# A change to a kernel

A Trainium2 kernel in raw Bass. Each change is traced through the code before it is run; then its result is given, and at the end why.

## The inputs

From the reference program:

~~~python
D_MODEL = 1024
BATCH = 1
SEQ = 256
DEPTH = 2
HEAD_DIM = 64
RET_HEADS = 4
FOX_HEADS = 4
RWKV_HEADS = 4
RET_W = RET_HEADS * HEAD_DIM
FOX_W = FOX_HEADS * HEAD_DIM
RWKV_W = RWKV_HEADS * HEAD_DIM
RET_CHUNK = 128
FOX_BLOCK = 128
ROPE_BASE = 10000.0
DECAY_LORA = 64
AAA_LORA = 64
GATE_LORA = 128
N_BRANCH = 3
D_FF = -(-(8 * D_MODEL) // (3 * 256)) * 256
NORM_EPS = 1e-6
RET_GN_EPS = 1e-5
RWKV_GN_EPS = 64e-5
RET_COLS = 4 * RET_W
FOX_COLS = 3 * FOX_W + FOX_HEADS
RWKV_COLS = 3 * RWKV_W + DECAY_LORA + AAA_LORA + GATE_LORA
GATE_COLS = N_BRANCH * D_MODEL
IN_COLS = RET_COLS + FOX_COLS + RWKV_COLS + GATE_COLS
GRID_W = 64
NQ_A = 4
NKV_A = 2
NQ_B = 4
NKV_B = 2
NH_C = 4
NQ_D = 4
NKV_D = 2
DIFF_DIM = HEAD_DIM // 2
BRANCH_W = 4 * HEAD_DIM
D_MIX = 4 * BRANCH_W
D_IN = (2 * NQ_A + 2 * NKV_A) * HEAD_DIM + (2 * NQ_B + 2 * NKV_B) * HEAD_DIM + 4 * NH_C * HEAD_DIM + (2 * NQ_D + 2 * NKV_D) * 2 * DIFF_DIM
Q_BLOCK = 128
WINDOW = 128
NA_KH = 8
NA_KW = 16
EPS = 1e-6
def setup_inputs(seed=0):
    out = dict(first_inputs(seed))
    for name, value in second_inputs(seed + 1).items():
        if name != "x":
            out[name + "_2"] = value
    return out
def setup_inputs(seed=0):
    import zlib
    import numpy as np
    out = dict(_drawn_inputs(seed))
    spreads = {}
    factors = {'ret_gn': 5.982,
     'fox_q_norm': 8.0,
     'fox_k_norm': 8.0,
     'rwkv_k_k': 8.0,
     'rwkv_k_a': 5.208,
     'rwkv_gn': 5.814,
     'norm_g_2': 6.055,
     'qn_a_2': 8.0,
     'kn_a_2': 8.0,
     'sink_b_2': 8.0,
     'rpb_c_2': 8.0,
     'lam_k1_2': 2.983,
     'lam_q2_2': 6.989,
     'lam_k2_2': 8.0,
     'subln_d_2': 8.0,
     'final_g_2': 2.783}
    for name, (base, spread) in spreads.items():
        noise = np.random.default_rng([zlib.crc32(name.encode()), seed]).standard_normal(out[name].shape)
        drawn = base * np.exp(spread * noise) if base else spread * noise
        out[name] = __import__('jax').numpy.asarray(drawn.astype(out[name].dtype))
    for name, factor in factors.items():
        out[name] = (out[name] * factor).astype(out[name].dtype)
    return out
~~~

## The kernel

This version passes the check below. Parts that the changes do not touch are left out, as marked.

~~~python
from contextlib import ExitStack
import numpy as np
import concourse.bass as bass
from concourse import mybir
F32 = mybir.dt.float32
F32R = mybir.dt.float32r
ALU = mybir.AluOpType
ACT = mybir.ActivationFunctionType
AX = mybir.AxisListType
P = 128
D = 1024
KT = D // P
S = 256
NT = S // P
DEPTH = 2
HD = 64
NH = 4
W4 = NH * HD
# ... lines 19 to 49 left out
def constant_tables():
# ... lines 51 to 79 left out
    def both(c, s, name):
        for k, a in (("c", c), ("s", s)):
            t[f"rope_{name}_{k}"] = a.reshape(NT, P, HD).transpose(1, 0, 2).reshape(P, NT * HD)
# ... lines 83 to 113 left out
def seen(t, causal):
    return (slice(0, P), slice(P, P + S))[t] if causal else slice(t * S, t * S + S)
def put(ap, at, n):
    dims = [list(d) for d in ap.ap]
    dims.insert(at, [0, n])
    return bass.AP(tensor=ap.tensor, offset=ap.offset, ap=dims)
class Signal:
    def __init__(self, ctx, nc, name, per, step=1, credit=0):
        self.sem = ctx.enter_context(nc.semaphore(name)) if isinstance(name, str) else name
        self.per, self.step, self.credit = per, step, credit
    def after(self, layer, k):
        return self.sem, layer * (self.per * self.step) + (k + self.credit) * self.step
# ... lines 126 to 128 left out
def build(nc, x_in, w_in, w_fox, lora_w, p_all, w_out, w_gate_up, w_down, cols, vec1, mu, w_in2, w_out2,
          vec2, rpb, tables, out):
    with ExitStack() as ctx:
        def sb(name, shape):
            return ctx.enter_context(nc.sbuf_tensor(name, shape, F32))
        def sig(name, per, step=1, credit=0):
            return Signal(ctx, nc, name, per, step, credit)
        bank = [ctx.enter_context(nc.psum_tensor(f"bank{b}", [P, 512], F32)) for b in range(8)]
# ... lines 137 to 140 left out
        arena = sb("arena", [P, 8192])
# ... lines 142 to 144 left out
        yT = sb("yT", [P, 3, 2, S])
# ... lines 146 to 152 left out
        tab, at = {}, 0
# ... lines 154 to 160 left out
        def v2(n):
            return vec[:, VEC2[n][0]:VEC2[n][0] + VEC2[n][1]]
# ... lines 163 to 165 left out
        z2 = arena[:, 0:NT * D_IN2].rearrange("p (t c) -> p t c", t=NT)
# ... lines 167 to 197 left out
        st = small[:, 16:512]
# ... lines 199 to 210 left out
        def goes_on(first, per):
            return Signal(ctx, nc, first.sem, per, first.step, credit=DEPTH * first.per)
# ... lines 213 to 218 left out
        in_hi = sig("in_high_done", 23)
        in_hi2 = goes_on(in_hi, G2)
        in_lo = sig("in_low_done", 23)
# ... lines 222 to 228 left out
        g_full = sig("g_full", 23)
# ... lines 230 to 237 left out
        ret_st = sig("ret_st", 4)
        ret_y = sig("ret_y", 1)
# ... lines 240 to 247 stand in the diff
        fox_ss = sig("fox_ss", 1)
        fox_rstd = sig("fox_rstd", 1)
# ... lines 250 to 254 left out
        class Att:
            def __init__(self, tag, items, branches, first=None):
                self.sc = goes_on(first.sc, items) if first else sig(f"{tag}_scored", items)
                self.mx = goes_on(first.mx, items) if first else sig(f"{tag}_maxed", items)
                self.ex = goes_on(first.ex, items) if first else sig(f"{tag}_exped", items)
# ... lines 260 to 265 stand in the diff
        rs_d = sig("rw_diff", 4)
        rs_u = sig("rw_shifted", 1)
# ... lines 268 to 326 left out
        b_out = goes_on(g_out, G2)
        b_ss = sig("b_ss", 1)
        b_rs = sig("b_rs", 1)
        b_lam = sig("b_lam", 1)
        b_lame = sig("b_act", 2)
# ... lines 332 to 339 stand in the diff
        b_mix = sig("b_mix", 4)
        b_mtp = sig("b_mtp", 4)
        b_mT = sig("b_mT", 4)
# ... lines 343 to 358 left out
        f_qk = carve(5120, 2048)[0].rearrange("p (a h s) -> p a h s", a=2, h=NH)
        a_s = carve(10752, 1024)[0].rearrange("p (b c) -> p b c", b=2)
# ... lines 361 to 366 stand in the diff
        m_tt, m_pr = (carve(b, 512)[0].rearrange("p (s a i c) -> p s a i c", s=2, a=2, i=2) for b in (2048, 3072))
        w_ep, w_em, w_lw = carve(2048, 512, 512, 512)
# ... lines 369 to 384 left out
        w_y, w_c2 = carve(11520, 512, 256)
# ... lines 386 to 392 left out
        def rows_of(half):
            return slice(half * HD, half * HD + HD)
# ... lines 395 to 402 left out
        bias = carve(6656, 2048)[0].rearrange("p (t h s) -> p t h s", t=NT, h=NH)
        b_w = carve(8704, 1024)[0].rearrange("p (b c) -> p b c", b=2)
        b_eg_t = carve(9728, 512)[0]
        b_t2 = carve(10240, 512)[0]
        q_t2 = carve(8704, 768)[0].rearrange("p (t h c) -> p t h c", t=NT, h=6)
        mixT = [arena[:, D_IN2 * NT + b * 512:D_IN2 * NT + (b + 1) * 512].rearrange("p (k s) -> p k s", k=2) for b in range(3)]
# ... lines 409 to 411 left out
        nmax, psum_ = stats[:, 0:40], stats[:, 40:80]
        def rows4(ap):
            return ap.rearrange("p (t c) -> p t c", t=NT)
        def head_pairs(r, first, heads):
            return [r[:, t, first + 2 * i:first + 2 * i + 2, :] for i in range(heads // 2) for t in range(NT)]
# ... lines 417 to 420 left out
        def _(sp):
            sp.dma_start(fresh[:, 0:4], x_in[:, 0:4]).then_inc(x_in_s.sem, 16)
            sp.dma_start(fresh[:, 4:8], x_in[:, 4:8]).then_inc(x_in_b.sem, 16)
            def load(signals, free, s, view, source):
                for f in free:
                    sp.wait_ge(*f)
                sp.dma_start(view, source).then_inc(signals[s].sem, 16)
# ... lines 428 to 431 left out
            for l in range(DEPTH):
                ll = slice(l, l + 1)
                for n in range(len(IN_STARTS)):
                    free = [g_full.after(l, n - 3)] if n >= 4 else [ffn_before(l, n)] if l else []
# ... lines 436 to 463 left out
            for l in range(DEPTH):
                ll = slice(l, l + 1)
                for n in range(G2):
                    if n < 4:
                        free = [ffn_before(DEPTH, n) if l == 0 else b_full.after(l - 1, G2) if n == 0 else wo2.after(l - 1, 1 + SLOT2[G2:].index(n))]
                    else:
                        free = [b_full.after(l, n - 3)]
# ... lines 471 to 484 left out
        def _(pe):
# ... lines 486 to 526 left out
            def fill(l, first, end):
                for n in range(first, end):
                    g, half, k2 = 11 + n // 4, n // 2 % 2, n % 2
                    if n % 4 == 0:
                        pe.wait_ge(*in_lo.after(l, g + 1))
                        pe.wait_ge(*g_out.after(l, 10 if g == 12 else g - 3))
                    for k in range(4 * k2, 4 * k2 + 4):
                        w = [v[:, k, half * P:(half + 1) * P] for v in split_operands(g)]
                        for i, (a, b) in enumerate(passes(w, (h_high[:, k, :], x_low[:, k, :]))):
                            last = mm(bank[g % 4][:, half * 256:(half + 1) * 256], a, b,
                                      start=k == 0 and i == 0, stop=k == KT - 1 and i == 2)
                    if n % 4 == 3:
                        last.then_inc(g_full.sem, 1)
# ... lines 540 to 577 left out
            def y_transposes(l, b, src, ready, k, done, to):
                pe.wait_ge(*ready.after(l, k))
                for c in range(2):
                    for t in range(NT):
                        last = tp(to[:, c * S + t * P:c * S + (t + 1) * P], src[:, t * W4 + c * P:t * W4 + (c + 1) * P], ident)
                last.then_inc(done.sem, 1)
# ... lines 584 to 598 left out
            def attention(l, a, i0, b0, items, comps, v, outputs_free=None, causal=False):
                def scores(*ns):
                    for n in ns:
                        if n >= 2:
                            pe.wait_ge(*a.ex.after(l, i0 + n - 1))
                    for t in range(NT):
                        for n in ns:
                            q, k = items[n]
                            c = seen(t, causal)
                            last = mm(bank[4 + n % 2][:, c], q[:, t * P:(t + 1) * P], k[:, 0:c.stop - c.start], start=True, stop=True)
                            if t == 1:
# ... lines 610 to 616 stand in the diff
                        w = b_w[:, h % 2, :]
                    if h >= 1:
                        pe.wait_ge(*a.pt.after(l, b0 + h))
                    for kt in range(NT):
                        for t in range(kt if causal else 0, NT):
                            c, i = (kt * NT + t - (kt if causal else 0)) * P, seen(t, causal).start + kt * P
                            last = tp(bank[6][:, c:c + P], w[:, i:i + P], ident)
                    last.then_inc(a.tp.sem, 1)
                def values(h):
                    pe.wait_ge(*a.pt.after(l, b0 + h + 1))
                    if h == 0 and outputs_free is not None:
                        pe.wait_ge(*outputs_free)
                    for t in range(NT):
                        o = bank[7][:, (t * NH + h) * HD:(t * NH + h + 1) * HD]
                        end = t if causal else NT - 1
                        for kt in range(end + 1):
                            c = (kt * NT + t - (kt if causal else 0)) * P
# ... lines 634 to 640 stand in the diff
                pe.wait_ge(*norms.spread_out.after(2 * l, 1))
                pe.wait_ge(*f_out.after(l, 1))
# ... lines 643 to 669 left out
            def rw_decay_sums(l):
# ... lines 671 to 674 left out
                for t in range(NT):
                    for i in range(2):
                        c = (t * 2 + i) * 4
                        last = mm(bank[6][:, c:c + 4], w_lw[:, head_cols(t, i, n=P)], tab["sel"], start=True, stop=True)
                last.then_inc(rw_fs.sem, 1)
# ... lines 680 to 686 stand in the diff
                for i in range(2):
                    tp(bank[4][:, i * S:i * S + P], w_x[:, t, 0, 2 * i:2 * i + 2].rearrange("p h c -> p (h c)"), ident)
# ... lines 689 to 694 left out
            def rt_matrices(l, t):
                pe.wait_ge(*rt_T.after(l, 2 * t + 2))
                if t == 0:
                    pe.wait_ge(*y_T.after(l, 2))
# ... lines 699 to 897 left out
            for l in range(DEPTH):
# ... lines 899 to 923 left out
                fill(l, 4, 6)
                scores, weigh, values = attention(
                    l, fox, 0, 0, [(f_qk[0:HD + 2, 0, h, :], f_qk[0:HD + 2, 1, h, :]) for h in range(NH)], 1,
# ... lines 927 to 950 stand in the diff
                    fill(l, n, n + 1)
                    rt_matrices(l, t)
                    fill(l, n + 1, n + 3)
# ... lines 954 to 972 left out
                    else:
# ... lines 974 to 979 left out
                        merge(l, 0, (2,))
# ... lines 981 to 987 stand in the diff
                ffn(l)
            def piece(l, n, blocks=range(KT)):
                if n >= 2 * G2:
# ... lines 991 to 994 left out
                    if n == 2 * G2:
                        pe.wait_ge(*b_out.after(l, G2))
# ... lines 997 to 1017 left out
                if t == 0:
                    pe.wait_ge(*in_lo2.after(l, g + 1))
                    if g >= 4 and g % 2 == 0:
                        pe.wait_ge(*b_out.after(l, g - 2))
# ... lines 1022 to 1027 left out
            def turn(l, base, jobs, ready, nready):
                pe.wait_ge(*ready.after(l, nready))
                for n, pieces in enumerate(jobs):
                    for i, piece in enumerate(pieces):
                        last = tp(bank[4 + n][:, i * P:(i + 1) * P], piece, ident)
                    last.then_inc(b_tp.sem, 1)
            def rows(n, w=HD):
                return slice(n % (P // w) * w, n % (P // w) * w + w)
            shared = [(q_T[rows(n), n // 2, :], k_T[rows(n), 0, :]) for n in range(NH)]
            own = [(q_T[rows(n), n // 2, :], k_T[rows(n), n // 2, :]) for n in range(NH)]
            thin = [(q_T[rows(n, 32), n // 4, :], k_T[rows(n, 32), 0, :]) for n in range(2 * NH)]
            qk_c = z2[:, :, 1536:2048].rearrange("p t (h c) -> p t h c", c=HD)
            for l in range(DEPTH):
                for n in range(10):
                    piece(l, n)
                    if n == 4:
                        sum_squares(2 * DEPTH + l)
# ... lines 1045 to 1113 stand in the diff
                piece(l, 27)
                values(0)
                scores(4, 5)
                weigh(1)
# ... lines 1118 to 1129 left out
                pe.wait_ge(*b_mT.after(l, 4))
# ... lines 1131 to 1138 left out
        def _(act):
            f = nc.scalar.activation
            def norm(e, source, save=None):
                for j in range(4):
# ... lines 1143 to 1148 left out
                    f(squares[:, 2 * j:2 * j + 2, :], source[:, 2 * j:2 * j + 2, :], ACT.Square).then_inc(norms.sq.sem, 1)
                if save is not None:
                    act.dma_start(x_kept, source).then_inc(save.sem, 16)
            def sums(e):
                act.wait_ge(*norms.summed.after(e, 1))
                f(sumsq, bank[4][:, 0:8].rearrange("p (t c) -> p t c", t=NT)[:, :, 0], ACT.Copy).then_inc(norms.sums.sem, 1)
# ... lines 1155 to 1158 left out
            def in_split2(l, n):
                act.wait_ge(*ring_in2[n % 4].after(l, n // 4 + 1))
                f(high2[l][n % 3][:], ring[:, n % 4, :].rearrange("p (k n) -> p k n", k=KT), ACT.Copy).then_inc(in_hi2.sem, 1)
            def in_split(l, n, slots, done):
                act.wait_ge(*slots[n % 4].after(l, n // 4 + 1))
                f(in_high[n % 2][:], ring[:, n % 4, :].rearrange("p (k n) -> p k n", k=KT), ACT.Copy).then_inc(done.sem, 1)
# ... lines 1165 to 1167 left out
            def group(l, g, split=True):
# ... lines 1169 to 1184 left out
                else:
                    m = 2 * GATE_ORDER[g - 11]
                    f(gate[:, m:m + 2, :], b, ACT.Copy).then_inc(g_out.sem, 1)
# ... lines 1188 to 1191 left out
            def gate_tanh(l, i):
                act.wait_ge(*gt_n.after(l, i + 1))
                g_ = gate[:, 16 - 8 * i:24 - 8 * i, :]
                f(g_, g_, ACT.Tanh, scale=0.5).then_inc(gt.sem, 1)
# ... lines 1196 to 1202 stand in the diff
                        if comps == 1:
                            act.wait_ge(*a.tp.after(l, b0 + n - 1))
                        else:
                            act.wait_ge(*mixd.after(l, n // 2))
                    for t in range(NT):
                        i = (i0 + n) * 2 + t
# ... lines 1209 to 1214 stand in the diff
                    w = seen(1, causal).stop
                    f(a_pt[:, h % 2, 0:w], bank[6][:, 0:w], ACT.Copy).then_inc(a.pt.sem, 1)
                return exps, copy
# ... lines 1218 to 1222 left out
            for l in range(DEPTH):
# ... lines 1224 to 1232 left out
                f(rows4(lo)[:, :, 2 * HD:W4], rw[:, :, 3 * W4 + 2 * HD:4 * W4], ACT.Tanh, scale=0.5).then_inc(rl_e.sem, 1)
# ... lines 1234 to 1241 left out
                f(w_lw_a, w_lw_a, ACT.Tanh, scale=0.5).then_inc(rl_ez.sem, 1)
                act.wait_ge(*rl_mm.after(l, 3))
                f(w_g, bank[4][:], ACT.Copy).then_inc(rl_g.sem, 1)
# ... lines 1245 to 1249 left out
                f(w_ex, w_t1, ACT.Exp).then_inc(rw_ex.sem, 1)
                act.wait_ge(*rw_fs.after(l, 1))
                f(w_f3[:, 0:16], bank[6][:, 0:16], ACT.Copy).then_inc(rw_fc.sem, 1)
                act.wait_ge(*rw_fd.after(l, 1))
                f(w_fe, w_fe, ACT.Exp).then_inc(rw_fe.sem, 1)
# ... lines 1255 to 1262 left out
                f(r_eg.rearrange("p (t c) -> p t c", t=NT), rf[:, :, 3 * W4:4 * W4], ACT.Tanh, scale=0.5).then_inc(ret_eg.sem, 1)
                act.drain()
                f(f_sp, f_sp, ACT.Ln, bias=one_col).then_inc(fox_sp.sem, 1)
                group(l, 10)
                group(l, 11)
                for a in range(2):
                    for t in range(NT):
                        act.wait_ge(*fox_tp.after(l, 2 * a + t + 1))
                        f(f_qk[0:HD + 2, a, :, t * P:(t + 1) * P],
                          bank[4 + 2 * a + t][0:HD + 2, :].rearrange("p (h s) -> p h s", h=NH), ACT.Copy)\
                            .then_inc(fox_qk.sem, 1)
                exps, copy = attention(l, fox, 0, 0, 1, lambda n: a_s[:, n % 2, :], causal=True)
                exps(0)
# ... lines 1276 to 1289 stand in the diff
                        f(to, bank[4 + i][:].rearrange("p (a b s) -> p a b s", a=2, b=2), ACT.Copy).then_inc(rt_T.sem, 1)
                    if t == 0:
# ... lines 1292 to 1323 left out
                    for c in range(2):
                        last = f(w_y[rows_of(c), t * W4:(t + 1) * W4], bank[4 + c][rows_of(c), 0:W4], ACT.Copy)
                    last.then_inc(rt_yc.sem, 1)
# ... lines 1327 to 1333 stand in the diff
                        act.wait_ge(*used)
                    f(w_split[part if pair is None else pair][:, 0, :], ring[:, 3 * half + part, :], ACT.Copy).then_inc(w_hi[part].sem, 1)
# ... lines 1336 to 1364 left out
            def pair_out(l, g):
                act.wait_ge(*b_full.after(l, g + 2))
                for t in range(NT):
                    last = f(z2[:, t, g * 256:(g + 2) * 256], bank[(g + t) % 4][:], ACT.Copy, scale=rstd_x[:, t:t + 1])
                last.then_inc(b_out.sem, 2)
            def next_high(l, g):
                act.wait_ge(*b_full.after(l, g + 1))
                in_split2(l, g + 3)
            def turned(l, n, width, scale):
                for i, (to, cols, s_) in enumerate(((q_T, 512, scale), (k_T, width, 1.0))):
                    act.wait_ge(*b_tp.after(l, n + i + 1))
                    f(to[:, 0:cols // S, :], bank[4 + i][:, 0:cols].rearrange("p (h s) -> p h s", s=S), ACT.Copy, scale=s_)\
                        .then_inc(b_qk.sem, 1)
            def gate_sigmoid(l, c0):
                e = b_eg_t.rearrange("p (t c) -> p t c", t=NT)
                f(e, z2[:, :, c0:c0 + W4], ACT.Tanh, scale=0.5).then_inc(b_eg.sem, 1)
            qs = HD ** -0.5
            for l in range(DEPTH):
# ... lines 1383 to 1387 left out
                pair_out(l, 0)
                next_high(l, 2)
                act.wait_ge(*b_lam.after(l, 1))
# ... lines 1391 to 1439 stand in the diff
                copy(3)
                turned(l, 6, 256, 32 ** -0.5)
                act.wait_ge(*b_full.after(l, G2))
                scaled(z2[:, :, (G2 - 1) * 256:G2 * 256], bank[(G2 - 1) % 4][:].rearrange("p (t c) -> p t c", t=2), rstd_x)\
                    .then_inc(b_out.sem, 1)
                fetch_x(l, x_saved2, x_back2)
# ... lines 1446 to 1452 stand in the diff
                if l + 1 < DEPTH:
                    in_split2(l + 1, 0)
                exps(4)
                exps(5)
# ... lines 1457 to 1464 left out
                act.wait_ge(*att.y.after(l, 4))
# ... lines 1466 to 1469 left out
                else:
# ... lines 1471 to 1475 left out
                    f(root[:], bank[4][:, 0:S], ACT.Sqrt, scale=1.0 / D, bias=eps6).then_inc(norms.root.sem, 1)
        @block.vector
        def _(dve):
            tt, ts, cp, red = nc.vector.tensor_tensor, nc.vector.tensor_scalar, nc.vector.tensor_copy, nc.vector.tensor_reduce
            stt, rec = nc.vector.scalar_tensor_tensor, nc.vector.reciprocal
# ... lines 1481 to 1510 left out
            def in_split2(l, n):
                dve.wait_ge(*in_hi2.after(l, n + 1))
                tt(in_low[n % 4][:], ring[:, n % 4, :].rearrange("p (k n) -> p k n", k=KT), high2[l][n % 3][:].bitcast(F32),
                   ALU.subtract).then_inc(in_lo2.sem, 1)
# ... lines 1515 to 1521 left out
            def half_split(l, n, half):
                dve.wait_ge(*in_hi.after(l, n + 1))
                k = slice(4 * half, 4 * half + 4)
                last = tt(in_low[n % 4][:, k, :], ring[:, n % 4, :].rearrange("p (k n) -> p k n", k=KT)[:, k, :],
                          in_high[n % 2][:, k, :].bitcast(F32), ALU.subtract)
                if half:
                    last.then_inc(in_lo.sem, 1)
            def in_split(l, n, high, low):
                dve.wait_ge(*high.after(l, n + 1))
                tt(in_low[n % 4][:], ring[:, n % 4, :].rearrange("p (k n) -> p k n", k=KT), in_high[n % 2][:].bitcast(F32),
                   ALU.subtract).then_inc(low.sem, 1)
# ... lines 1533 to 1549 left out
            def centre(dst, src, n, mean):
                red(mean, src, AX.X, ALU.add)
                fence()
                ts(mean, mean, 1.0 / HD, None, ALU.mult)
                fence()
# ... lines 1555 to 1560 stand in the diff
                    src = bank[4 + n % 2][:]
                    w = seen(1, causal).stop
                    if mask is not None:
                        if n >= 2:
                            dve.wait_ge(*a.ex.after(l, i - 1))
                        shaped = [v if causal else v.rearrange("p (t s) -> p t s", t=NT) for v in (a_s[:, n % 2, 0:w], src[:, 0:w])]
                        tt(*shaped, mask(n), ALU.add)
                        fence()
                        src = a_s[:, n % 2, :]
                    m = nmax[:, 2 * i:2 * i + 2]
                    if causal:
                        for t in range(NT):
                            last = red(m[:, t:t + 1], src[:, seen(t, causal)], AX.X, ALU.max, negate=True)
                        last.then_inc(a.mx.sem, 1)
                    src = src.rearrange("p (t s) -> p t s", t=NT)
                    if not sink and not causal:
                        red(m, src, AX.X, ALU.max, negate=True).then_inc(a.mx.sem, 1)
                    elif sink:
                        red(m, src, AX.X, ALU.max)
                        fence()
                        ts(m, m, v2("sink")[:, n:n + 1], -1.0, ALU.max, ALU.mult).then_inc(a.mx.sem, 1)
                    if comps == 2 and n % 2:
# ... lines 1583 to 1592 stand in the diff
                rec(c, c)
                fence()
                ts(c[:, 2:4], c[:, 2:4], nlam, None, ALU.mult)
# ... lines 1596 to 1605 left out
            def normalise(sums):
                rec(sums, sums)
                fence()
                r = put(sums.rearrange("p (h t) -> p t h", t=NT), 3, HD)
                return tt(a_y.rearrange("p (t h c) -> p t h c", t=NT, h=NH),
                          bank[7][:].rearrange("p (t h c) -> p t h c", t=NT, h=NH), r, ALU.mult)
# ... lines 1612 to 1621 left out
            for l in range(DEPTH):
                fold(2 * l)
                dve.wait_ge(*wf_in.after(l, 1))
                tt(w_f[:], w_f[:], put(gain[:, 2 * l, :], 2, NH), ALU.mult).then_inc(f_gain.sem, 1)
# ... lines 1626 to 1639 left out
                stt(f_sp, fx, -1.0, fx, ALU.mult, ALU.min).then_inc(fox_x.sem, 1)
# ... lines 1641 to 1660 left out
                ts(w8, w8, 1e-24, None, ALU.max).then_inc(rk_ss.sem, 1)
                dve.wait_ge(*rl_e.after(l, 1))
                xg = rows4(lo)[:, :, 2 * HD:W4]
                ts(xg, xg, 0.5, 0.5, ALU.mult, ALU.add).then_inc(rl_s.sem, 1)
# ... lines 1665 to 1673 left out
                for i, (to, n) in enumerate(((w_lw, "w0"), (w_a, "a0"))):
                    dve.wait_ge(*rl_mm.after(l, i + 1))
                    tt(rows4(to), rows4(bank[6 + i][:]), put(v1(n), 1, NT), ALU.add).then_inc(rl_z.sem, 1)
                dve.wait_ge(*rl_ez.after(l, 1))
                ts(w_lw, w_lw, -0.5 * LOG_DECAY, -0.5 * LOG_DECAY, ALU.mult, ALU.add).then_inc(rw_lw.sem, 1)
# ... lines 1679 to 1708 left out
                tt(rows4(w_kt), k_, rows4(w_em), ALU.mult).then_inc(rw_pre.sem, 1)
# ... lines 1710 to 1712 left out
                head_sums(heads(rows4(f_n)), heads(fq), st[:, 0:16].rearrange("p (t h) -> p t h", t=NT)).then_inc(fox_ss.sem, 1)
# ... lines 1714 to 1718 left out
                stt(f_sp, fx, 0.0, f_sp, ALU.min, ALU.subtract).then_inc(fox_lf.sem, 1)
# ... lines 1720 to 1732 left out
                ts(f_ka[:, :, :, HD:HD + 1], c_sum, -1.0, None, ALU.mult).then_inc(fox_aug.sem, 1)
                head_sums(r_y.rearrange("p (g c) -> p g c", c=HD), c8, st[:, 32:40]).then_inc(ret_var.sem, 1)
                in_split(l, 12, in_hi, in_lo)
                in_split(l, 13, in_hi, in_lo)
                def ret_end():
                    dve.wait_ge(*ret_eg.after(l, 1))
                    stt(rows4(r_eg), rows4(r_eg), 1.0, rf[:, :, 3 * W4:4 * W4], ALU.add, ALU.mult)
                    fence()
                    tt(rows4(r_eg), rows4(r_eg), put(v1("ret_gn"), 1, NT), ALU.mult)
                    dve.wait_ge(*ret_rstd.after(l, 1))
# ... lines 1743 to 1752 stand in the diff
                def gate_scale(l, i, half):
                    dve.wait_ge(*g_out.after(l, 15 + 4 * i))
                    g_ = gate[:, 16 - 8 * i + 4 * half:20 - 8 * i + 4 * half, :]
                    last = tt(g_, g_, put(root[:], 1, 4), ALU.mult)
# ... lines 1757 to 1760 left out
                def merged(n):
# ... lines 1762 to 1768 left out
                    if i == 0:
                        stt(g_, g_, 1.0, src, ALU.add, ALU.mult).then_inc(mg_out.sem, 1)
# ... lines 1771 to 1780 left out
                for t in range(NT):
# ... lines 1782 to 1801 left out
                    for v in range(1, LEVELS):
                        kinds = slice(0 if v < LEVELS - 1 else 1, 2)
                        both = [[b[:, 0:S].rearrange("p (a i c) -> p a i c", a=2, i=2)[:, kinds] for b in bank[4 + n:6 + n]] for n in (2, 0)]
# ... lines 1805 to 1870 left out
                    if t == 1:
                        last.then_inc(y_ready.sem, 1)
# ... lines 1873 to 1940 left out
            for l in range(DEPTH):
                in_split2(l, 2)
                fold(2 * DEPTH + l)
                for n in range(3, 5):
                    in_split2(l, n)
                def qk6(c0):
# ... lines 1947 to 1953 stand in the diff
                dve.wait_ge(*b_out.after(l, 2))
                dve.wait_ge(*x_saved2.after(l, 1))
                a12 = st[:, 100:112].rearrange("p (t h) -> p t h", t=NT)
                head_sums(q_t1, qk6(0), a12).then_inc(b_ss.sem, 1)
                dve.wait_ge(*vec2_in.after(l, 1))
                q0, k0 = VEC2["lam_q1"][0], VEC2["lam_k1"][0]
                tt(st[:, 260:324], vec[:, q0:q0 + 64], vec[:, k0:k0 + 64], ALU.mult)
                fence()
                red(st[:, 200:202], st[:, 260:324].rearrange("p (a c) -> p a c", a=2), AX.X, ALU.add).then_inc(b_lam.sem, 1)
# ... lines 1963 to 1966 left out
                for h0, h1, n in ((0, 4, "qn_a"), (4, 6, "kn_a")):
                    tt(q_rot[:, :, h0:h1, :], q_rot[:, :, h0:h1, :], put(put(v2(n), 1, h1 - h0), 1, NT), ALU.mult)
                fence()
# ... lines 1970 to 2009 stand in the diff
                          mixing={5: lambda l: half_split2(l + 1, 0, 1), 7: lambda l: half_split2(l + 1, 1, 1)} if ahead else {})
                silu_gate(l, 4, 3072)
# ... lines 2012 to 2014 left out
                dve.wait_ge(*att.y.after(l, 4))
                y8, t8, o8 = (v.rearrange("p (g c) -> p g c", c=HD) for v in (a_y, b_t2, bank[7][:]))
                dve.wait_ge(*b_lame.after(l, 2))
                red(st[:, 228:236], t8, AX.X, ALU.add).then_inc(b_dss.sem, 1)
# ... lines 2019 to 2037 left out
            for k0, k1 in OUT_PIECES:
                tt(squares[:, k0:k1, :], x_gained[:, k0:k1, :], put(root[:], 1, k1 - k0), ALU.mult).then_inc(fin.sem, 1)
        @block.gpsimd
        def _(pool):
# ... lines 2042 to 2069 left out
            for l in range(DEPTH):
# ... lines 2071 to 2074 left out
                for t in range(NT):
                    nc.gpsimd.tensor_tensor(bias[:, t].rearrange("p h (r c) -> p h r c", r=4), bias_raw[:, t],
                                            put(near[:, t], 1, NH), ALU.add).then_inc(bias_ok.sem, 1)
# ... lines 2078 to 2100 left out
    for first, step, n in ((0, 2, "mix_norm"), (1, 2, "ffn_norm"), (2 * DEPTH, 1, "norm_g_2")):
# ... lines 2102 to 2143 left out
~~~

## The check

Each version is built for the chip and then run in the instruction-level simulator with its race detector on. The run must end, and the outputs must be finite and agree with the reference within bounds. A version can fail by a data race, a semaphore race, a deadlock, NaN or inf, wrong values, a read of memory that it has not written, or a refusal by the build. The simulator fills memory that was never written with NaN and refuses most reads of bytes that still belong to an earlier tile.

## Change 1, to the kernel above

~~~diff
--- before.py
+++ after.py
@@ -240,8 +240,8 @@
         ret_var = sig("ret_var", 1)
         ret_rstd = sig("ret_rstd", 1)
         ret_eg = sig("ret_eg", 1)
-        y_ready = sig("y_ready", 3)
-        y_tp = sig("y_tp", 3)
+        y_ready = sig("y_ready", 2)
+        y_tp = sig("y_tp", 2)
         y_T = sig("y_T", 3)
         fox_x = sig("fox_x", 1)
         fox_sp = sig("fox_sp", 1)
@@ -260,6 +260,7 @@
                 self.tp = goes_on(first.tp, 4 * branches) if first else sig(f"{tag}_ptrans", 4 * branches)
                 self.pt = goes_on(first.pt, 4 * branches) if first else sig(f"{tag}_pcopied", 4 * branches)
                 self.y = goes_on(first.y, branches) if first else sig(f"{tag}_y", branches)
+                self.nm = goes_on(first.nm, 12) if first else sig(f"{tag}_normed", 4)
         fox = Att("fox", 4, 1)
         att = Att("att", 20, 4, fox)
         mixd = sig("diff_mixed", 4)
@@ -332,8 +333,7 @@
         b_rot = sig("b_rot", 3)
         b_tp = sig("b_tp", 8)
         b_qk = sig("b_qk", 8)
-        b_sink = sig("b_sink", 1)
-        b_sinke = sig("b_sinke", 1)
+        b_gT = sig("b_gate_turned", 3)
         b_dss = sig("b_dss", 1)
         b_drs = sig("b_drs", 1)
         b_eg = sig("b_eg", 4)
@@ -361,6 +361,7 @@
         a_p = carve(11776, 1024)[0].rearrange("p (b c) -> p b c", b=2)
         a_pt = carve(12800, 1024)[0].rearrange("p (b c) -> p b c", b=2)
         a_y = carve(13824, 512)[0]
+        gT = a_y.rearrange("p (k s) -> p k s", k=2)
         m_ka = carve(0, 512)[0].rearrange("p (o i c) -> p o i c", o=2, i=2)
         m_at = carve(512, 512)[0].rearrange("p (o a i c) -> p o a i c", o=2, a=2, i=2)
         lo, w_ex, w_t1, w_t2 = carve(0, 512, 512, 512, 512)
@@ -610,7 +611,7 @@
                                 last.then_inc(a.sc.sem, 1)
                 def weigh(h):
                     if comps == 1:
-                        pe.wait_ge(*a.ex.after(l, i0 + h + 1))
+                        pe.wait_ge(*a.nm.after(l, i0 + h + 1))
                         w = a_p[:, h % 2, :]
                     else:
                         pe.wait_ge(*mixd.after(l, h + 1))
@@ -634,7 +635,18 @@
                             last = mm(o, a_pt[:, h % 2, c:c + P], v(kt, h), start=kt == 0, stop=kt == end)
                     if h == NH - 1:
                         last.then_inc(a.y.sem, 1)
-                return scores, weigh, values
+                def pair_values(i):
+                    pe.wait_ge(*a.pt.after(l, b0 + 2 * i + 2))
+                    if i == 0 and outputs_free is not None:
+                        pe.wait_ge(*outputs_free)
+                    for kt in range(NT):
+                        q0 = kt * P if causal else 0
+                        for o in range(2):
+                            last = mm(bank[7][rows_of(o), i * S + q0:(i + 1) * S], v(kt, 2 * i + o), a_pt[:, o, kt * S:kt * S + S - q0],
+                                      start=kt == 0, stop=kt == NT - 1)
+                    if i == 1:
+                        last.then_inc(a.y.sem, 1)
+                return scores, weigh, pair_values if comps == 1 else values
             def rw_difference(l):
                 pe.wait_ge(*g_out.after(l, 4))
                 pe.wait_ge(consts_in.sem, 16)
@@ -680,7 +692,6 @@
             def rt_transposes(l, t):
                 if t == 0:
                     pe.wait_ge(*rw_pre.after(l, 1))
-                    pe.wait_ge(*y_ready.after(l, 2))
                 else:
                     pe.wait_ge(*rt_yc.after(l, t))
                 pe.sem_inc(passed.sem, 1)
@@ -927,24 +938,19 @@
                     lambda kt, h: rf[:, kt, FOX0 + 2 * W4 + h * HD:FOX0 + 2 * W4 + (h + 1) * HD], causal=True)
                 pe.wait_ge(*fox_qk.after(l, 4))
                 scores(0, 1)
-                fill(l, 6, 8)
+                fill(l, 6, 9)
                 weigh(0)
-                fill(l, 8, 9)
                 scores(2, 3)
-                values(0)
                 weigh(1)
                 fill(l, 9, 11)
-                values(1)
+                values(0)
                 weigh(2)
                 fill(l, 11, 13)
-                values(2)
                 weigh(3)
                 fill(l, 13, 14)
-                values(3)
+                values(1)
                 y_transposes(l, 0, r_y, y_ready, 1, y_tp, bank[6])
-                fill(l, 14, 15)
-                fill(l, 15, 16)
-                y_transposes(l, 1, a_y, y_ready, 2, y_tp, bank[7])
+                fill(l, 14, 16)
                 for t in range(NT):
                     n = 16 + 17 * t
                     rt_transposes(l, t)
@@ -981,7 +987,7 @@
                         rt_output(l, 1)
                         merge(l, 0, (3,))
                 merge(l, 1, range(3))
-                y_transposes(l, 2, w_y, y_ready, 3, y_tp, bank[4])
+                y_transposes(l, 2, w_y, y_ready, 2, y_tp, bank[4])
                 merge(l, 1, (3,))
                 merge(l, 2)
                 project(l)
@@ -1045,69 +1051,35 @@
                 rotated = [head_pairs(q_rot, 0, 4), head_pairs(q_rot, 4, 2)]
                 turn(l, 0, rotated, b_rot, 1)
                 piece(l, 10)
-                scores, weigh, values = attention(l, att, 0, 0, shared, 1, lambda kt, h: z2[:, kt, 384 + h % 2 * HD:448 + h % 2 * HD])
-                pe.wait_ge(*b_qk.after(l, 2))
-                scores(0, 1)
-                piece(l, 11)
-                weigh(0)
-                piece(l, 12)
-                scores(2, 3)
-                values(0)
-                weigh(1)
-                piece(l, 13)
-                values(1)
-                weigh(2)
-                piece(l, 14)
-                values(2)
-                weigh(3)
-                turn(l, 2, rotated, b_rot, 2)
-                values(3)
-                piece(l, 15)
-                scores, weigh, values = attention(l, att, 4, 4, shared, 1, lambda kt, h: z2[:, kt, 1152 + h % 2 * HD:1216 + h % 2 * HD],
-                                                  b_mT.after(l, 1))
-                pe.wait_ge(*b_qk.after(l, 4))
-                scores(0, 1)
-                y_transposes(l, 0, a_y, b_mix, 1, b_mtp, bank[7])
-                piece(l, 16)
-                weigh(0)
-                piece(l, 17)
-                scores(2, 3)
-                values(0)
-                weigh(1)
-                piece(l, 18)
-                values(1)
-                weigh(2)
-                piece(l, 19)
-                values(2)
-                weigh(3)
-                turn(l, 4, [head_pairs(qk_c, 0, 4), head_pairs(qk_c, 4, 4)], b_out, 8)
-                values(3)
-                piece(l, 20)
-                scores, weigh, values = attention(l, att, 8, 8, own, 1, lambda kt, h: z2[:, kt, 2048 + h * HD:2112 + h * HD],
-                                                  b_mT.after(l, 2))
-                pe.wait_ge(*b_qk.after(l, 6))
-                scores(0, 1)
-                y_transposes(l, 1, a_y, b_mix, 2, b_mtp, bank[7])
-                piece(l, 21)
-                weigh(0)
-                piece(l, 22)
-                scores(2, 3)
-                values(0)
-                weigh(1)
-                piece(l, 23)
-                values(1)
-                weigh(2)
-                piece(l, 24)
-                values(2)
-                weigh(3)
-                turn(l, 6, rotated, b_rot, 3)
-                values(3)
-                piece(l, 25)
+                def attend(n, items, v, free, after):
+                    scores, weigh, values = attention(l, att, 4 * n, 4 * n, items, 1, v, free)
+                    p = 11 + 5 * n
+                    pe.wait_ge(*b_qk.after(l, 2 * n + 2))
+                    scores(0, 1)
+                    piece(l, p)
+                    piece(l, p + 1)
+                    weigh(0)
+                    scores(2, 3)
+                    weigh(1)
+                    piece(l, p + 2)
+                    pe.wait_ge(*att.pt.after(l, 4 * n + 2))
+                    y_transposes(l, n, b_eg_t, b_mix, n + 1, b_mtp, bank[6])
+                    values(0)
+                    pe.wait_ge(*b_gT.after(l, n + 1))
+                    weigh(2)
+                    piece(l, p + 3)
+                    weigh(3)
+                    after()
+                    values(1)
+                    piece(l, p + 4)
+                attend(0, shared, lambda kt, h: z2[:, kt, 384 + h % 2 * HD:448 + h % 2 * HD], None, lambda: turn(l, 2, rotated, b_rot, 2))
+                attend(1, shared, lambda kt, h: z2[:, kt, 1152 + h % 2 * HD:1216 + h % 2 * HD], b_mT.after(l, 1),
+                       lambda: turn(l, 4, [head_pairs(qk_c, 0, 4), head_pairs(qk_c, 4, 4)], b_out, 8))
+                attend(2, own, lambda kt, h: z2[:, kt, 2048 + h * HD:2112 + h * HD], b_mT.after(l, 2), lambda: turn(l, 6, rotated, b_rot, 3))
                 scores, weigh, values = attention(l, att, 12, 12, thin, 2,
                                                   lambda kt, h: z2[:, kt, 2944 + h % 2 * HD:3008 + h % 2 * HD], b_mT.after(l, 3))
                 pe.wait_ge(*b_qk.after(l, 8))
                 scores(0, 1)
-                y_transposes(l, 2, a_y, b_mix, 3, b_mtp, bank[7])
                 piece(l, 26)
                 scores(2, 3)
                 weigh(0)
@@ -1196,7 +1168,7 @@
             def y_copy(l, b, tp_s, to, from_bank, done, scale=1.0):
                 act.wait_ge(*tp_s.after(l, b + 1))
                 f(to, from_bank[:].rearrange("p (c s) -> p c s", c=2), ACT.Copy, scale=scale).then_inc(done.sem, 1)
-            def attention(l, a, i0, b0, comps, source, causal=False):
+            def attention(l, a, i0, b0, comps, source, causal=False, sink=False):
                 def exps(n):
                     act.wait_ge(*a.mx.after(l, i0 + n + 1))
                     if n >= 2:
@@ -1209,6 +1181,8 @@
                         c = seen(t, causal)
                         last = f(a_p[:, n % 2, c], source(n)[:, c], ACT.Exp,
                                  bias=nmax[:, i:i + 1], accum_out=psum_[:, i:i + 1])
+                    if sink:
+                        last = f(st[:, 204 + 2 * n:206 + 2 * n], nmax[:, (i0 + n) * 2:(i0 + n) * 2 + 2], ACT.Exp, bias=v2("sink")[:, n:n + 1])
                     last.then_inc(a.ex.sem, 1)
                 def copy(h):
                     act.wait_ge(*a.tp.after(l, b0 + h + 1))
@@ -1276,14 +1250,15 @@
                 exps(1)
                 copy(0)
                 group(l, 12)
+                copy(1)
                 exps(2)
-                copy(1)
                 exps(3)
                 copy(2)
                 group(l, 13)
                 copy(3)
+                act.wait_ge(*fox.y.after(l, 1))
+                f(yT[:, 1], bank[7][:].rearrange("p (c s) -> p c s", c=2), ACT.Copy, scale=0.5).then_inc(y_T.sem, 1)
                 y_copy(l, 0, y_tp, yT[:, 0], bank[6], y_T, 0.25)
-                y_copy(l, 1, y_tp, yT[:, 1], bank[7], y_T, 0.5)
                 for t in range(NT):
                     for i, to in enumerate((m_art, m_bk)):
                         act.wait_ge(*rt_tp.after(l, 2 * t + i + 1))
@@ -1327,7 +1302,7 @@
                     if t == 0:
                         group(l, 18)
                 gate_tanh(l, 2)
-                y_copy(l, 2, y_tp, yT[:, 2], bank[4], y_T, 0.5)
+                y_copy(l, 1, y_tp, yT[:, 2], bank[4], y_T, 0.5)
                 def high(part, it, half, use, used=None, pair=None):
                     act.wait_ge(*ring_in[3 * half + part].after(l, use + (FFN_BASE[3 * half + part] + 1)))
                     if used is not None:
@@ -1391,49 +1366,52 @@
                 f(st[:, 200:202], st[:, 200:202], ACT.Exp).then_inc(b_lame.sem, 1)
                 next_high(l, 3)
                 pair_out(l, 2)
+                gate_sigmoid(l, 512)
                 next_high(l, 4)
                 turned(l, 0, 256, qs)
+                def gate_copy(n):
+                    if n:
+                        act.wait_ge(*b_mT.after(l, n))
+                    y_copy(l, n, b_mtp, gT, bank[6], b_gT, 0.5)
                 exps, copy = attention(l, att, 0, 0, 1, lambda n: bank[4 + n % 2])
                 exps(0)
                 exps(1)
+                pair_out(l, 4)
+                next_high(l, 5)
                 copy(0)
-                pair_out(l, 4)
+                copy(1)
                 exps(2)
-                copy(1)
-                gate_sigmoid(l, 512)
-                next_high(l, 5)
+                gate_copy(0)
                 exps(3)
                 copy(2)
+                next_high(l, 6)
                 copy(3)
                 turned(l, 2, 256, qs)
-                next_high(l, 6)
                 pair_out(l, 6)
-                exps, copy = attention(l, att, 4, 4, 1, lambda n: a_s[:, n % 2, :])
+                gate_sigmoid(l, 1280)
+                exps, copy = attention(l, att, 4, 4, 1, lambda n: a_s[:, n % 2, :], sink=True)
                 exps(0)
                 exps(1)
-                y_copy(l, 0, b_mtp, mixT[0], bank[7], b_mT, 0.5)
+                next_high(l, 7)
                 copy(0)
-                next_high(l, 7)
+                copy(1)
                 exps(2)
-                copy(1)
-                gate_sigmoid(l, 1280)
+                gate_copy(1)
                 exps(3)
+                copy(2)
                 next_high(l, 8)
-                copy(2)
-                act.wait_ge(*b_sink.after(l, 1))
-                f(st[:, 204:212], st[:, 204:212], ACT.Exp).then_inc(b_sinke.sem, 1)
                 copy(3)
                 turned(l, 4, 512, qs)
                 pair_out(l, 8)
+                gate_sigmoid(l, 2304)
                 next_high(l, 9)
                 exps, copy = attention(l, att, 8, 8, 1, lambda n: a_s[:, n % 2, :])
                 exps(0)
                 exps(1)
-                y_copy(l, 1, b_mtp, mixT[1], bank[7], b_mT, 0.5)
                 copy(0)
+                copy(1)
                 exps(2)
-                copy(1)
-                gate_sigmoid(l, 2304)
+                gate_copy(2)
                 exps(3)
                 pair_out(l, 10)
                 copy(2)
@@ -1446,7 +1424,6 @@
                 exps, copy = attention(l, att, 12, 12, 2, lambda n: bank[4 + n % 2])
                 exps(0)
                 exps(1)
-                y_copy(l, 2, b_mtp, mixT[2], bank[7], b_mT, 0.5)
                 exps(2)
                 exps(3)
                 copy(0)
@@ -1555,6 +1532,19 @@
                 tt(dst, src, put(mean, 2, HD), ALU.subtract)
                 fence()
             def attention(l, a, i0, n_items, comps, mask, sink=False, splits={}, between={}, causal=False, mixing={}):
+                def normed(n):
+                    i = i0 + n
+                    dve.wait_ge(*a.ex.after(l, i + 1))
+                    c = psum_[:, 2 * i:2 * i + 2]
+                    if sink:
+                        tt(c, c, st[:, 204 + 2 * n:206 + 2 * n], ALU.add)
+                        fence()
+                    rec(c, c)
+                    fence()
+                    for t in range(NT):
+                        p = a_p[:, n % 2, seen(t, causal)]
+                        last = ts(p, p, c[:, t:t + 1], None, ALU.mult)
+                    last.then_inc(a.nm.sem, 1)
                 for n in range(n_items):
                     i = i0 + n
                     dve.wait_ge(*a.sc.after(l, i + 1))
@@ -1583,10 +1573,13 @@
                         if n in mixing:
                             mixing[n](l)
                         mix_pair(l, a, n // 2)
+                    if n in between:
+                        between[n]()
+                    if comps == 1 and n % 2:
+                        normed(n - 1)
+                        normed(n)
                     if n in splits:
                         splits[n](l)
-                    if n in between:
-                        between[n]()
             def mix_pair(l, a, h):
                 dve.wait_ge(*a.ex.after(l, 12 + 2 * h + 2))
                 c = psum_[:, 24 + 4 * h:28 + 4 * h]
@@ -1743,10 +1736,9 @@
                     tt(c8, c8, put(st[:, 40:48], 2, HD), ALU.mult)
                     fence()
                     tt(r_y, r_c, r_eg, ALU.mult).then_inc(y_ready.sem, 1)
-                attention(l, fox, 0, 4, 1, lambda n: tab["causal"], causal=True, splits={3: lambda l: in_split(l, 14, in_hi, in_lo)},
-                          between={3: ret_end})
-                dve.wait_ge(*fox.y.after(l, 1))
-                normalise(psum_[:, 0:8]).then_inc(y_ready.sem, 1)
+                attention(l, fox, 0, 4, 1, lambda n: tab["causal"], causal=True, between={3: lambda: half_split(l, 14, 0)},
+                          splits={3: lambda l: half_split(l, 14, 1)})
+                ret_end()
                 in_split(l, 15, in_hi, in_lo)
                 def four(ap):
                     return ap.rearrange("p (h c) -> p h c", h=NH)
@@ -1947,7 +1939,13 @@
                     return z2[:, :, c0:c0 + 384].rearrange("p t (h c) -> p t h c", c=HD)
                 def silu_gate(l, n, c0):
                     dve.wait_ge(*b_eg.after(l, n))
-                    stt(rows4(b_eg_t), rows4(b_eg_t), 1.0, z2[:, :, c0:c0 + W4], ALU.add, ALU.mult)
+                    return stt(rows4(b_eg_t), rows4(b_eg_t), 1.0, z2[:, :, c0:c0 + W4], ALU.add, ALU.mult)
+                def gate_ready(l, n, c0):
+                    silu_gate(l, n, c0).then_inc(b_mix.sem, 1)
+                def gated_turned(n):
+                    dve.wait_ge(*att.y.after(l, n + 1))
+                    dve.wait_ge(*b_gT.after(l, n + 1))
+                    tt(mixT[n], bank[7][:].rearrange("p (k s) -> p k s", k=2), gT, ALU.mult).then_inc(b_mT.sem, 1)
                 def gated():
                     fence()
                     tt(a_y, a_y, b_eg_t, ALU.mult).then_inc(b_mix.sem, 1)
@@ -1970,40 +1968,30 @@
                 rope(q_rot, q_t1, q_t2, q_rot, 6, "axial", 16).then_inc(b_rot.sem, 1)
                 for n in range(5, 7):
                     in_split2(l, n)
-                attention(l, att, 0, 4, 1, None, splits={1: lambda l: in_split2(l, 7)})
+                def split_gate(n, g, c0):
+                    def both(l):
+                        in_split2(l, n)
+                        gate_ready(l, g, c0)
+                    return both
+                attention(l, att, 0, 4, 1, None, splits={1: split_gate(7, 1, 512)})
                 dve.wait_ge(*b_out.after(l, 6))
                 rope(q_rot, q_t1, q_t2, qk6(768), 6, "full", 32).then_inc(b_rot.sem, 1)
                 in_split2(l, 8)
-                silu_gate(l, 1, 512)
                 dve.wait_ge(*b_lame.after(l, 1))
                 tt(nlam, st[:, 201:202], st[:, 200:201], ALU.subtract)
                 fence()
                 tt(nlam, nlam, v2("lam_init"), ALU.subtract)
-                dve.wait_ge(*att.y.after(l, 1))
-                normalise(psum_[:, 0:8])
-                gated()
+                gated_turned(0)
                 window = tab["window"].rearrange("p (t s) -> p t s", t=NT)
-                attention(l, att, 4, 4, 1, lambda n: window, sink=True, splits={1: lambda l: in_split2(l, 9), 3: lambda l: in_split2(l, 10)})
-                fence()
-                s8 = st[:, 204:212]
-                tt(s8.rearrange("p (h t) -> p h t", t=NT), nmax[:, 8:16].rearrange("p (h t) -> p h t", t=NT),
-                   put(v2("sink"), 2, NT), ALU.add).then_inc(b_sink.sem, 1)
+                attention(l, att, 4, 4, 1, lambda n: window, sink=True,
+                          splits={1: split_gate(9, 2, 1280), 3: lambda l: in_split2(l, 10)})
                 in_split2(l, 11)
-                silu_gate(l, 2, 1280)
-                dve.wait_ge(*b_sinke.after(l, 1))
-                dve.wait_ge(*att.y.after(l, 2))
-                tt(s8, s8, psum_[:, 8:16], ALU.add)
-                fence()
-                normalise(s8)
-                gated()
+                gated_turned(1)
                 dve.wait_ge(*bias_ok.after(l, 2))
-                attention(l, att, 8, 4, 1, lambda n: bias[:, :, n, :], splits={1: lambda l: in_split2(l, 12)})
+                attention(l, att, 8, 4, 1, lambda n: bias[:, :, n, :], splits={1: split_gate(12, 3, 2304)})
                 dve.wait_ge(*b_out.after(l, 12))
                 rope(q_rot, q_t1, q_t2, qk6(2560), 6, "half", 16).then_inc(b_rot.sem, 1)
-                silu_gate(l, 3, 2304)
-                dve.wait_ge(*att.y.after(l, 3))
-                normalise(psum_[:, 16:24])
-                gated()
+                gated_turned(2)
                 ahead = l + 1 < DEPTH
                 attention(l, att, 12, 8, 2, None,
                           splits={3: lambda l: half_split2(l + 1, 0, 0), 5: lambda l: half_split2(l + 1, 1, 0)} if ahead else {},
~~~

### Trace

1. Hunks in order.
 - `y_ready`, `y_tp` drop to 2 per layer.
 - `Att.nm` is added (4 per layer for fox, 12 for att). `b_sink`/`b_sinke` go and `b_gT` (3) comes.
 - `gT` aliases `a_y`.
 - PE: `weigh` waits `nm`. `pair_values` writes bank 7 transposed. `rt_transposes` loses its `y_ready` 2 wait. The fox schedule is reordered. `y_transposes` 2 waits `y_ready` 2. `attend` replaces three written-out branches, and gates are transposed through bank 6.
 - ACT: sink exponentials go to `st[:,204:212]`. Copies are reordered, yT[:,1] is copied directly from bank 7, `gate_copy` is added, and `gate_sigmoid` moves earlier.
 - DVE: `normed`, `gate_ready` and `gated_turned` are added. `splits` and `between` swap order, and `ret_end` moves after the attention.

2. `pair_values` shapes. The stationary operand is v, [128 keys, 64]; the moving one is `a_pt[:, o, kt*S : kt*S+S-q0]`. `weigh` places causal blocks at (0,0)→0, (0,1)→128, (1,1)→(2+1-1)*128=256. With kt=1 the read is 256..384, width 128, going to queries 128..256. The non-causal case reads 256..512. Both match. Outputs start at partitions 0 and 64, which are separate quadrants, so the two `start` flags do not clear each other. Pair i=1 starts only after pair 0 has finished. Row o*64+c of column block i is channel i*128+o*64+c, which is the layout of `yT` and `mixT`.

3. Is `a_pt` overwritten early? `copy(2)` waits tp 3, given by `weigh(2)`, which PE issues after `values(0)`. Matmuls complete in program order, so the reads are done. `copy(3)` follows in the same way. Bank 6 before fox `y_transposes`: `values(1)` waits pt 4, so `copy(3)` has drained it.

4. `normed`: it waits `ex` n+1, then does reciprocal, fence and scaling of `a_p`. `exps(n)` for n≥2 waits tp n-1, so it overwrites only after the transposes of n-2. The sink term is written before the `ex` increment on the same queue. st 204+2n for n=0..3 covers 204..212. The slot is [P,2] in t order, as is `c`.

5. Fox deadlock check. DVE at n=3 waits in_hi 15 in `half_split(l,14,0)` before `normed(2)`. The body of `group` that issues this high part is left out; with `in_high[n%2]` double-buffered, group 12 is the one that frees it. `group(12)` needs g_full for fill n=7, which is inside `fill(6,9)`, issued before `weigh(0)`. It precedes `exps(2)` and `copy(2)`, so no cycle shows. `fill(11,13)` reaches n=12 and waits in_lo 15, which follows `normed(3)`. That needs `exps(3)`, which waits mx 4 and tp 2. It closes.

6. Is the removed `y_ready` 2 wait missed? It covered the DVE read of bank 7 and the end of fox. Now `y_transposes(0)` waits `y_ready` 1, set in `ret_end` after all DVE attention work, so banks 4 and 5 are free of DVE. Bank 7 is now read by ACT, and `rt_matrices` at t=0 waits `y_T` 2, which counts both ACT copies. Merge waits are left out.

7. Second model, branch 0. ACT runs `exps(0)`, `exps(1)`, then `pair_out(4)` on b_full 6 (piece 11, issued before `weigh(0)`), then the copies. PE piece 12 needs in_lo2 7 (split 6, done before the DVE attention) and b_out 4. DVE at n=1: `normed` 0 and 1, split 7 (high from `next_high(4)`), then `gate_ready` on b_eg 1. PE then transposes `b_eg_t` into bank 6 after pt 2. `gate_copy(0)` waits b_mtp 1, and `weigh(2)` waits b_gT 1. `exps(2)` sits before `gate_copy` and needs tp 1 and mx 3. No cycle.

8. Branches 1 and 2. Piece 18 needs split 9, done at DVE n=1. Piece 20 needs split 10 (high from `next_high(7)`, on b_full 8) and b_out 8 from `pair_out(6)`, on b_full 8 = piece 15. Piece 22 needs split 11, high from `next_high(8)`, on b_full 9 = piece 17. Piece 24 needs b_out 10 from `pair_out(8)`, on b_full 10 = piece 19. `pair_out(10)` waits b_full 12 = piece 23, ahead of `weigh(2)`. All progress.

9. `gT` reuse: `gate_copy(n)` waits b_mT n, set by `gated_turned(n-1)`, the reader. Bank 7 reuse waits b_mT through `outputs_free`. `b_eg_t` reuse: `gate_sigmoid(l,1280)` follows `gate_copy(0)`, whose b_mtp 1 wait ends the PE reads.

10. What orders the moved `gate_sigmoid` after its input? `pair_out(l,2)` writes `z2[:, t, 512:1024]` with two ACT instructions. The next ACT instruction is `gate_sigmoid(l, 512)`, reading `z2[:, :, c0:c0 + W4]`, columns 512..768. Neither helper holds a drain, and `gate_sigmoid` has no wait. Before the change, copies and exps lay between: `copy(1)` waited tp 2, which PE gave after piece 12, and that piece waits b_out 4. That chain ordered the read after the write; now the two are adjacent.

11. Does ACT queue order suffice? The ACT queue is a strict FIFO for issue, but the Trainium skill's VectorE page says no drain bubble makes a same-engine read-after-write safe. It reports a ScalarE accumulator output read stale by the next op. The kernel's own code agrees: `act.drain()` stands before `f(f_sp, f_sp, ACT.Ln...)`. So the write of `z2` and the tanh read are unordered.

12. Other moved gates. `gate_sigmoid(l,1280)` reads 1280..1536, written by `pair_out(4)`. DVE waited b_out 6, then b_rot 2, PE `turn`, then `turned(2)` waits on it, so it is ordered. `gate_sigmoid(l,2304)` comes right after `pair_out(l,8)`, which writes 2048..2560. It reads 2304..2560, with no wait between. This is the same fault a second time.

13. Weighing. The transposed values, the scaling and the schedule close. The adjacent ACT write and read of `z2` at 512 and again at 2304 occur on every run, with nothing ordering them. No earlier fault appears in the first model. The forecast is that the race detector reports a data race on `z2` between the second copy of `pair_out(l,2)` and the gate tanh. The remaining doubt is whether the detector treats adjacent ScalarE instructions as ordered.

Verdict before the run: it fails with a data race (chance of passing: 19 in 100).

### Result

The version failed with a data race.

~~~text
RaceCondition: Single-core race (core 0)
READ(arena) without proper synchronization with prior op WRITE(arena) which is Activation instruction #395, but this READ is only synchronized with Activation instructions through #391.
Prior Instruction I-7076 : ACT Activation wait:S[g_full]>=50 out=[dt.float32@arena_set+512:[[8192, 128], [1, 512]]] in=[dt.float32@bank2_set:[[512, 128], [1, 512]], 0, dt.float32@small_set+4:[[512, 128], [1, 1]], 0] func=ActivationFunctionType.Copy 
Current Instruction I-7078 : ACT Activation out=[dt.float32@scratch_set+9728:[[14336, 128], [1, 512]]] in=[dt.float32@arena_set+512:[[8192, 128], [3328, 2], [1, 256]], 0, 0.5, 0] func=ActivationFunctionType.Tanh  update:S[b_eg]++1
~~~

## Trying a fix

Steps 10 and 11 found this. WRITE #395, out `arena_set+512`, is the first copy of `pair_out(l,2)`; the READ I-7078 is the tanh of `gate_sigmoid(l, 512)`, synchronised only through #391. A drain inside the helper also covers step 12's 2304 pair and every other call.

~~~diff
--- before.py
+++ after.py
@@ -1353,4 +1353,5 @@
             def gate_sigmoid(l, c0):
                 e = b_eg_t.rearrange("p (t c) -> p t c", t=NT)
+                act.drain()
                 f(e, z2[:, :, c0:c0 + W4], ACT.Tanh, scale=0.5).then_inc(b_eg.sem, 1)
             qs = HD ** -0.5
~~~

The drain makes ScalarE finish both copies of `pair_out` before the tanh starts, at 512 and 2304 alike, as the kernel already does before the `ACT.Ln` instruction. No semaphore count or buffer changes, and a drain waits only for earlier ACT work, so it adds no cycle. The message comes from the second model, so the first has run. A later race on `gT`, bank 6 or bank 7 could still be hidden, but their waits close by the printed lines. Chance of passing: 82 in 100.

The patched version passed the check.

The pass confirms that a drain orders the tanh behind the copies; the patched version was not run on a chip. The patch cures the fault, also at 2304, though no run tested that call alone. At 1280 it adds order that step 12 shows is not needed: that tanh now also waits for `pair_out(l, 6)`, so that overlap is given up. The call whose count `silu_gate(l, 4, 3072)` waits for is in left-out lines, so whether it needs the drain cannot be judged here. Nothing of the change is undone.

## Why change 1 failed

The rule comes from the message: ACT queue order is no synchronisation. Before the change, the wait that step 10 names covered the 512 gate. At 2304, `copy(1)` waited for `weigh(1)`, which waited for the count of `copy(0)`, issued after `pair_out(l, 8)`.

The Trainium skill's VectorE page says that AWS's compiler treats a same-engine read-after-write as needing a semaphore. Its measured stale cases are a next-op scalar operand and the tail of a tile the previous op wrote. At 512 the second copy's head is read, and the first copy has an instruction in between, so chip harm is unclear and not run. At 2304 the last 256 of each copy's 512 columns are read, those of the second copy after those of the first; chip harm is not shown there either.

The trace in hindsight. Step 10 decided it, with step 11 giving the rule. Step 13 is false in one detail: "between the second copy of `pair_out(l,2)` and the gate tanh". The message names the first copy, out of bank 2; the second reads bank 3. Other counts recount correctly, among them `b_out` 4 for piece 12 and b_full 12 = piece 23. Step 12's second fault, at 2304, was not run by itself; the patched version drains before that tanh too. The result settles step 13's doubt: the detector does not treat neighbouring ScalarE instructions as ordered. Step 5's reading of `group` and step 6's merge waits rested on left-out lines; the pass of the patched version shows no fault there in the simulator.

To carry over. When an instruction is moved up next to a producer on the same engine, list the waits it used to sit behind and check that one of them, or a new wait or drain, still covers the producer's completion.
